# A change to a kernel

A Trainium2 kernel in raw Bass for eight cores. Each change is traced through the code before it is run; then its result is given, and at the end why.

## The inputs

From the reference program:

~~~python
D_MODEL = 1024
BATCH = 8
SEQ = 4096
DEPTH = 1
HEAD_DIM = 64
MIX_WIDTH = D_MODEL
ATTN_WIDTH = MIX_WIDTH // 2
SGU_WIDTH = MIX_WIDTH - ATTN_WIDTH
N_Q_HEADS = ATTN_WIDTH // HEAD_DIM
N_KV_HEADS = 2
Q_PER_KV = N_Q_HEADS // N_KV_HEADS
KV_WIDTH = N_KV_HEADS * HEAD_DIM
N_SGU_HEADS = 8
SGU_HEAD_DIM = SGU_WIDTH // N_SGU_HEADS
WINDOW = 128
BLOCK = 128
CHUNK = 128
NORM_EPS = 1e-5
NEG_INF = -1e30
SPLIT_SIZES = (ATTN_WIDTH, KV_WIDTH, KV_WIDTH, ATTN_WIDTH, SGU_WIDTH, SGU_WIDTH, SGU_WIDTH)
IN_WIDTH = sum(SPLIT_SIZES)
kernel_name = "hybrid_swa_sink_gmlp_parallel_heads"
def setup_inputs(seed: int = 0) -> dict:
    key = jax.random.key(seed)
    ks = jax.random.split(key, 12)
    f32 = jnp.float32
    x = jax.random.normal(ks[0], (BATCH, SEQ, D_MODEL), f32)
    norm_g = 1.0 + 0.02 * jax.random.normal(ks[1], (DEPTH, D_MODEL), f32)
    w_in = jax.random.normal(ks[2], (DEPTH, D_MODEL, IN_WIDTH), f32) * D_MODEL ** -0.5
    b_in = 0.02 * jax.random.normal(ks[3], (DEPTH, IN_WIDTH), f32)
    attn_sinks = 0.5 * jax.random.normal(ks[4], (DEPTH, N_Q_HEADS), f32)
    sgu_ln_g = 1.0 + 0.02 * jax.random.normal(ks[5], (DEPTH, SGU_WIDTH), f32)
    sgu_ln_b = 0.02 * jax.random.normal(ks[6], (DEPTH, SGU_WIDTH), f32)
    sgu_w = jax.random.normal(ks[7], (DEPTH, N_SGU_HEADS, CHUNK, CHUNK), f32) * CHUNK ** -0.5
    sgu_b = 1.0 + 0.02 * jax.random.normal(ks[8], (DEPTH, N_SGU_HEADS, CHUNK), f32)
    w_out = jax.random.normal(ks[9], (DEPTH, MIX_WIDTH, D_MODEL), f32) * MIX_WIDTH ** -0.5
    b_out = 0.02 * jax.random.normal(ks[10], (DEPTH, D_MODEL), f32)
    final_norm_g = 1.0 + 0.02 * jax.random.normal(ks[11], (D_MODEL,), f32)
    return {"x": x, "norm_g": norm_g, "w_in": w_in, "b_in": b_in,
            "attn_sinks": attn_sinks, "sgu_ln_g": sgu_ln_g, "sgu_ln_b": sgu_ln_b,
            "sgu_w": sgu_w, "sgu_b": sgu_b, "w_out": w_out, "b_out": b_out,
            "final_norm_g": final_norm_g}
~~~

## The kernel

This version passes the check below. Parts that the changes do not touch are left out, as marked.

~~~python
from contextlib import ExitStack
import itertools
import numpy as np
import ml_dtypes
import concourse.bass as bass
import concourse.mybir as mybir
from concourse.bass_utils import run_bass_kernel_spmd
F32 = mybir.dt.float32
BF16 = mybir.dt.bfloat16
AF = mybir.ActivationFunctionType
ALU = mybir.AluOpType
D = 1024
T = 4096
NCORES = 8
NT = T // 128
NS = T // 512
EPS = 1e-5
NCB = 22
CB_U, CB_VS, CB_ZS, CB_ZA, CB_Q, CB_K, CB_V = 0, 4, 8, 12, 16, 20, 21
PA_G, PA_BIAS, PA_ID, PA_W = 0, 8, 30, 94
PB_SINK, PB_LNB, PB_LNG, PB_BV, PB_MK, PB_MC, PB_W = 0, 4, 8, 12, 140, 332, 396
BLK_X, BLK_Y, BLK_Z = (0, 3), (1, 4), (2, 5)
S_BANK, V_BANK = 0, 4
POOL_W = ()
X1_BEHIND = (15, 16, 17, 18)
STIR = (24, 4)
LAST_PARTS = (512, 384, 128)
def build_program():
    nc = bass.Bass("TRN2", target_bir_lowering=False)
    def din(name, shape, dt=F32):
        return nc.dram_tensor(name, list(shape), dt, kind="ExternalInput").ap()
# ... lines 32 to 41 left out
    out_d = nc.dram_tensor("out", [T, D], F32, kind="ExternalOutput").ap()
    wout_v = wout_d.rearrange("(k p) c -> k p c", p=128)
    def x_rows(n):
        return x_d[n * 128:(n + 1) * 128, :]
    def out_rows(n):
        return out_d[n * 128:(n + 1) * 128, :]
    with ExitStack() as es:
        def sb(name, shape, dt):
            return es.enter_context(nc.sbuf_tensor(name, list(shape), dt))
        def sem(name):
            return es.enter_context(nc.semaphore(name))
        w_all = sb("w_all", [128, NCB, 8, 128], BF16)
        w_out = sb("w_out_bf", [128, 8, D], BF16)
        xa = sb("xa", [128, 4, D], F32)
        xe = sb("xe", [128, 4, D], F32)
# ... lines 57 to 66 left out
        PT = sb("PT", [128, 2, 1536], BF16)
        ET = sb("ET", [128, 2, 1536], BF16)
        LR = sb("LR", [128, 2, 512], F32)
# ... lines 70 to 75 left out
        WT = sb("WT_bf", [128, 8, 128], BF16)
# ... lines 77 to 80 left out
        gf = sb("gf_sb", [128, D], F32)
        nh = sb("neghalf", [128, 4], F32)
        eps_t = sb("eps_t", [128, 1], F32)
        dmy = sb("dmy", [128, 32], F32)
        st_ss = sb("st_ss", [128, 2, 4], F32)
        st_ms = sb("st_ms", [128, 2, 4], F32)
# ... lines 87 to 91 left out
        st_fs = sb("st_fs", [128, 4], F32)
        st_fm = sb("st_fm", [128, 4], F32)
        st_fr = sb("st_fr", [128, 4], F32)
        pp = es.enter_context(nc.psum_tensor("pp", [128, 8, 512], F32))
        gcol = pa[:, PA_G:PA_G + 8]
        bias_fm = pa[:, PA_BIAS:PA_BIAS + NCB]
        ident = pa[:, PA_ID:PA_W].bitcast(BF16)
        sinks = pb[:, PB_SINK:PB_SINK + 4]
        lnb, lng = pb[:, PB_LNB:PB_LNB + 4], pb[:, PB_LNG:PB_LNG + 4]
        bv_bc = pb[:, PB_BV:PB_BV + 128]
        mask6, mask_c = pb[:, PB_MK:PB_MC].bitcast(BF16), pb[:, PB_MC:PB_W].bitcast(BF16)
        mix32 = mixT[:].bitcast(F32).rearrange("p a b c -> p (a b c)")
        last_x, last_y = sgt[:, 0, :], sgt[:, 1, 0:LAST_PARTS[-1]]
        stage_wT = LR[:].rearrange("p a (h t) -> p (a h) t", t=128)
        full = [sem(f"full{b}") for b in range(8)]
        done = [sem(f"done{b}") for b in range(8)]
        s_sc, s_pv, s_et, s_ln, s_er = sem("s_sc"), sem("s_pv"), sem("s_et"), sem("s_ln"), sem("s_er")
        s_mk, s_fd, s_za, s_ma, s_ms = sem("s_mk"), sem("s_fd"), sem("s_za"), sem("s_ma"), sem("s_ms")
        s_uz, s_gv, s_bn, s_mv, s_ve, s_lr, s_vl = (sem(n) for n in ("s_uz", "s_gv", "s_bn", "s_mv", "s_ve", "s_lr", "s_vl"))
        s_sqx, s_msx, s_rsx, s_xna, s_xnd = (sem(n) for n in ("s_sqx", "s_msx", "s_rsx", "s_xna", "s_xnd"))
        s_bo, s_sqo, s_fm, s_fr, s_y, s_yd, s_yl = (sem(n) for n in ("s_bo", "s_sqo", "s_fm", "s_fr", "s_y", "s_yd", "s_yl"))
        s_wd, s_wp, s_init, s_zero, s_WT, s_es, s_cm = (sem(n) for n in ("s_wd", "s_wp", "s_init", "s_zero", "s_WT", "s_es", "s_cm"))
        s_gfm, s_root, s_end, s_lasty, s_bl = sem("s_gfm"), sem("s_root"), sem("s_end"), sem("s_lasty"), sem("s_bl")
        d_xa = [sem(f"d_xa{i}") for i in range(4)]
        d_xe = [sem(f"d_xe{i}") for i in range(4)]
        d_mx = [sem(f"d_mx{i}") for i in range(4)]
        d_xt = [sem(f"d_xt{i}") for i in range(4)]
        d_wo = [sem(f"d_wo{i}") for i in range(8)]
        d_pa, d_pb, d_bvs, d_wT, d_bsB, d_bout, d_gf = (sem(n) for n in ("d_pa", "d_pb", "d_bvs", "d_wT", "d_bsB", "d_bout", "d_gf"))
        d_o = [sem(f"d_o{i}") for i in range(4)]
        d_end, d_end0 = [sem(f"d_end{i}") for i in range(1, 5)], sem("d_end0")
        at, used = {}, [0] * 8
        def bank(b):
            return pp[:, b, :]
        def stage(cb):
            i = cb % 8
            return xe[:, i, :] if i < 4 else mix32[:, (i - 4) * D:(i - 3) * D]
        def landed(cb):
            i = cb % 8
            return (d_xe[i] if i < 4 else d_mx[i - 4]), 16 * (cb // 8 + 1)
        def converted(cb):
            if cb in POOL_W:
                return s_wp, POOL_W.index(cb) + 1
            return s_wd, cb + 1 - sum(p < cb for p in POOL_W)
        def wide(st, tt):
            return xT[:, st % 2, :, tt * 128:(tt + 1) * 128]
        def kslot(n):
            return (n // 4 % 3) * 4 + n % 4
        def rsx_of(st, tt):
            return 4 * st + tt + 1 if st < 2 else 7 + st
        def blk(i):
            return slice(i * 256, (i + 1) * 256)
        def tensor(e):
            issued = {"scores": 0, "products": 0}
            def banks_free(banks):
                for b in banks:
                    if used[b]:
                        e.wait_ge(done[b], used[b])
            def take(name, b):
                used[b] += 1
                at[name] = (b, used[b])
                if used[b] > 1:
                    e.wait_ge(done[b], used[b] - 1)
                if b < V_BANK and issued["scores"]:
                    e.wait_ge(s_et, issued["scores"])
                if V_BANK <= b < V_BANK + 2 and issued["products"]:
                    e.wait_ge(s_ma, issued["products"])
            def stir(count):
                for _ in range(count):
                    e.matmul(bank(0), lhsT=zsT[:, 0, 0:128], rhs=zsT[:, 0, :], start=True, stop=True)
# ... lines 162 to 172 left out
            def need_w(cb):
                s, v = converted(cb)
                e.wait_ge(s, v)
            def need_xT(st, tt):
                if st < 2:
                    b, k = at["T", st, tt]
                    e.wait_ge(done[b], k)
                else:
                    e.wait_ge(d_xt[tt], 16 * (st - 1))
            def fm(name, st, cb, b):
                take((name, st), b)
                for k in range(8):
                    i = e.matmul(bank(b), lhsT=w_all[:, cb, k, :], rhs=xT[:, st % 2, k, :], start=(k == 0), stop=(k == 7))
                i.then_inc(full[b], 1)
# ... lines 187 to 208 left out
            def vs(st, tt, b):
                take((f"vs{tt}", st), b)
                for k in range(8):
                    i = e.matmul(bank(b), lhsT=wide(st, tt)[:, k, :], rhs=w_all[:, CB_VS:CB_VS + 4, k, :], start=(k == 0), stop=(k == 7))
                i.then_inc(full[b], 1)
            def values(st, b):
                take(("v", st), b)
                for tt in range(4):
                    for k in range(8):
                        i = e.matmul(bank(b)[:, tt * 128:(tt + 1) * 128], lhsT=wide(st, tt)[:, k, :], rhs=w_all[:, CB_V, k, :],
                                     start=(k == 0 and tt == 0), stop=(k == 7), skip_group_check=True)
                i.then_inc(full[b], 1)
            def scores(n):
                st, j = n // 4, n % 4
                if n:
                    e.wait_ge(s_et, n)
                banks_free(range(S_BANK, S_BANK + 4))
                issued["scores"] += 1
                if j == 0:
                    for name in ("q0", "q1", "q2", "q3", "k"):
                        b, k = at[name, st]
                        e.wait_ge(done[b], k)
                cur, prev = kslot(n), kslot(n - 1) if n else kslot(n)
                def quarter(i, g, slot, qh, keys, part):
                    r, q0 = slice(g * 64, (g + 1) * 64), j * 128 + qh * 64
                    return e.matmul(pp[part * 64:(part + 1) * 64, S_BANK + i // 3 * 2 + i % 3 // 2, i % 3 % 2 * 256:(i % 3 % 2 + 1) * 256],
                                    lhsT=kT[r, slot, keys * 64:(keys + 1) * 64], rhs=qT[r, st % 2, :, q0:q0 + 64],
                                    start=True, stop=True, skip_group_check=True)
                def kind_z(g):
                    quarter(BLK_Z[g], g, cur, 0, 0, 0)
                    return quarter(BLK_Z[g], g, prev, 1, 1, 1)
                def kind_x(g):
                    quarter(BLK_X[g], g, cur, 1, 0, 0)
                    return quarter(BLK_X[g], g, cur, 1, 1, 1)
                def kind_y(g):
                    quarter(BLK_Y[g], g, prev, 0, 0, 0)
                    return quarter(BLK_Y[g], g, prev, 0, 1, 1)
                kind_x(0), kind_x(1)
                kind_y(0), kind_y(1)
                kind_z(0)
                kind_z(1).then_inc(s_sc, 1)
            def products(n):
                p2, cur, prev = n % 2, kslot(n), kslot(n - 1)
                banks_free((V_BANK, V_BANK + 1))
                issued["products"] += 1
                if n == 0:
                    e.wait_ge(s_mk, 1)
                else:
                    e.wait_ge(s_fd, 2 * n)
                    e.wait_ge(s_ma, n)
                if n % 4 == 0:
                    b, k = at["v", n // 4]
                    e.wait_ge(done[b], k)
                def half(qh, what, g):
                    return pp[g * 64:(g + 1) * 64, V_BANK + qh, what * 256:(what + 1) * 256]
                def weights(what, slot, r, g):
                    return ones64[r, :] if what else v_r[r, slot, g * 64:(g + 1) * 64]
                for what in range(1 if n else 2):
                    for kh, slot in ((0, cur), (1, prev)) if n else ((0, cur),):
                        r = slice(kh * 64, (kh + 1) * 64)
                        for g in range(2):
                            e.matmul(half(kh, what, g), lhsT=weights(what, slot, r, g), rhs=PT[r, p2, blk(BLK_Z[g])], start=what == 0,
                                     stop=False, skip_group_check=True)
                for what in range(2):
                    for qh, where, slot in ((1, BLK_X, cur), (0, BLK_Y, prev)) if n else ((1, BLK_X, cur),):
                        for g in range(2):
                            i = e.matmul(half(qh, what, g), lhsT=weights(what, slot, slice(0, 128), g),
                                         rhs=(ET if what and n else PT)[:, p2, blk(where[g])],
                                         start=n == 0 and what == 0, stop=True, skip_group_check=True)
                i.then_inc(s_pv, 1)
            def mix(st, jj, b):
                take((f"mix{jj}", st), b)
                if jj == 0:
                    e.wait_ge(s_vl, 4 * st + 4)
                for pc in range(4):
                    for hh in range(2):
                        i = e.matmul(bank(b)[hh * 64:(hh + 1) * 64, pc * 128:(pc + 1) * 128], lhsT=vln[:, pc, (2 * jj + hh) * 64:(2 * jj + hh + 1) * 64],
                                     rhs=WT[:, 2 * jj + hh, :], start=(pc == 0), stop=True, skip_group_check=True)
                i.then_inc(full[b], 1)
# ... lines 288 to 306 left out
            def half_out(n, hf, b):
                out(n, hf, b, 512 * hf, 512)
# ... lines 309 to 443 left out
            half_out(o, 1, 6)
            half_out(o + 1, 0, 0)
            mix(st, 1, 7)
            half_out(o + 1, 1, 6)
            scores(n + 2)
            products(n + 1)
            mix(st, 2, 7)
            half_out(o + 2, 0, 6)
            half_out(o + 2, 1, 0)
            mix(st, 3, 7)
            half_out(o + 3, 0, 6)
            scores(n + 3)
            products(n + 2)
            half_out(o + 3, 1, 7)
            half_out(n, 0, 0)
            half_out(n, 1, 6)
            products(n + 3)
            half_out(n + 1, 0, 7)
            half_out(n + 1, 1, 1)
            half_out(n + 2, 0, 2)
            half_out(n + 2, 1, 3)
            out(n + 3, 0, 0, 0, 512)
            out(n + 3, 1, 7, 512, 384)
            out(n + 3, 2, 6, 896, 128)
        def scalar(e):
            warmed = itertools.count(1)
            def warm(func):
                c = next(warmed)
                e.activation(out=dmy[:, c:c + 1], in_=dmy[:, 0:1], func=func)
            squared = {"x": 0, "o": 0, "last": None}
            def into_junk(which):
                if squared["last"]:
                    e.wait_ge(s_sqx if squared["last"] == "x" else s_sqo, squared[squared["last"]])
                squared[which] += 1
                squared["last"] = which
            def square_x(st, tt):
                e.wait_ge(d_xa[tt], 16 * (st + 1))
                into_junk("x")
                e.activation(out=junk[:], in_=xa[:, tt, :], func=AF.Square, accum_out=st_ss[:, st % 2, tt:tt + 1]).then_inc(s_sqx, 1)
            def scale_x(tt):
                e.wait_ge(s_rsx, rsx_of(0, tt))
                if tt == 3:
                    b, k = at["T", 0, 0]
                    e.wait_ge(full[b], k)
                e.activation(out=xn[:, tt % 3, :], in_=xa[:, tt, :], func=AF.Copy, scale=st_rs[:, 0, tt:tt + 1]).then_inc(s_xna, 1)
            def copy_T(st, tt):
                b, k = at["T", st, tt]
                e.wait_ge(full[b], k)
                e.activation(out=wide(st, tt), in_=bank(b).bitcast(BF16).rearrange("p (c t) -> p c t", c=8), func=AF.Copy).then_inc(done[b], 1)
            def fm(name, st, cb, dst, func):
                b, k = at[name, st]
                e.wait_ge(full[b], k)
                e.activation(out=dst, in_=bank(b), func=func, bias=bias_fm[:, cb:cb + 1]).then_inc(done[b], 1)
            def q(st, c):
                fm(f"q{c}", st, CB_Q + c, qT[:, st % 2, c, :], AF.Identity)
            def k(st):
                ks = (st % 3) * 4
                fm("k", st, CB_K, kT[:, ks:ks + 4, :].rearrange("p a b -> p (a b)"), AF.Identity)
            def gelu_u(st, c):
                if st:
                    e.wait_ge(s_ms, 4 * (st - 1) + c + 1)
                fm(f"u{c}", st, CB_U + c, uT[:, c, :], AF.Gelu)
            def gelu_vs(st, tt):
                b, k = at[f"vs{tt}", st]
                e.wait_ge(done[b], k)
                vb = tt
                e.activation(out=vs_f[:, vb, :], in_=vs_f[:, vb, :], func=AF.Gelu).then_inc(s_gv, 1)
            def silu_zs(st, c):
                if st:
                    e.wait_ge(s_uz, 4 * (st - 1) + c + 1)
                fm(f"zs{c}", st, CB_ZS + c, zsT[:, c, :], AF.Silu)
            def silu_za(st, c):
                if st and c == 0:
                    e.wait_ge(s_za, 4 * st)
                fm(f"za{c}", st, CB_ZA + c, zaT[:, c, :], AF.Silu)
            def exp_s(n):
                e.wait_ge(s_sc, n + 1)
                if n > 1:
                    e.wait_ge(s_pv, n - 1)
                e.activation(out=ET[:, n % 2, :].rearrange("p (g b) -> p g b", g=2),
                             in_=pp[:, S_BANK:S_BANK + 4, :].rearrange("p (g a) b -> p g (a b)", g=2)[:, :, 0:768], func=AF.Exp,
                             scale=0.125).then_inc(s_et, 1)
            def inverse(n):
                lb = n % 2
                e.wait_ge(s_pv, n + 1)
                if n > 1:
                    e.wait_ge(s_ma, n - 1)
                for c in range(4):
                    i = e.activation(out=LR[:, lb, c * 128:(c + 1) * 128].rearrange("p (h q) -> p h q", h=2),
                                     in_=pp[:, V_BANK:V_BANK + 2, 256 + c * 64:256 + (c + 1) * 64], func=AF.Ln, bias=esink[:, c:c + 1])
                i.then_inc(s_ln, 1)
                e.wait_ge(s_ln, n + 1)
                e.activation(out=LR[:, lb, :], in_=LR[:, lb, :], func=AF.Exp, scale=-1.0).then_inc(s_er, 1)
            def square_o(n, buf):
                for hf in range(2):
                    b, k = at[f"o{hf}", n]
                    e.wait_ge(done[b], k)
                into_junk("o")
                e.activation(out=junk[:], in_=buf[:, n % 4, :], func=AF.Square, accum_out=st_fs[:, n % 4:n % 4 + 1]).then_inc(s_sqo, 1)
            e.dma_start(out=pa[:], in_=pa_d).then_inc(d_pa, 16)
            e.wait_ge(s_init, 1)
# ... lines 545 to 575 left out
            e.wait_ge(d_pb, 16)
            e.activation(out=esink[:], in_=sinks, func=AF.Exp).then_inc(s_es, 1)
            q(0, 2)
            q(0, 3)
# ... lines 580 to 620 left out
            for st in range(1, NS - 1):
# ... lines 622 to 650 left out
                exp_s(n + 4)
                inverse(n + 3)
                square_o(o + 2, xe)
                warm(AF.Gelu)
                gelu_u(x1, 0)
                square_o(o + 3, xe)
                gelu_u(x1, 1)
                gelu_vs(x1, 0)
                gelu_u(x1, 2)
                gelu_vs(x1, 1)
                gelu_u(x1, 3)
                gelu_vs(x1, 2)
                gelu_vs(x1, 3)
                warm(AF.Silu)
                silu_zs(x1, 0)
                silu_zs(x1, 1)
                if more:
                    square_x(st + 3, 0)
                silu_zs(x1, 2)
                if more:
                    square_x(st + 3, 1)
                silu_zs(x1, 3)
                if more:
                    square_x(st + 3, 2)
                silu_za(x1, 0)
                silu_za(x1, 1)
                if more:
                    square_x(st + 3, 3)
                silu_za(x1, 2)
                silu_za(x1, 3)
            st, o = NS - 1, 4 * (NS - 2)
            n = 4 * st
            warm(AF.Exp)
            exp_s(n + 1)
            inverse(n)
            square_o(o, xe)
            exp_s(n + 2)
            inverse(n + 1)
            square_o(o + 1, xe)
            exp_s(n + 3)
            inverse(n + 2)
            square_o(o + 2, xe)
            square_o(o + 3, xe)
            inverse(n + 3)
            square_o(n, xa)
            tail_scalar(e, square_o)
        def root(e, s, sq, bias):
            e.activation(out=st_fr[:, s:s + 1], in_=sq, func=AF.Ln, scale=1.0 / D, bias=bias).then_inc(s_root, 1)
            e.wait_ge(s_root, 1)
            e.activation(out=st_fr[:, s:s + 1], in_=st_fr[:, s:s + 1], func=AF.Exp, scale=-0.5).then_inc(s_root, 1)
        LAST = NT - 1
        def tail_scalar(e, square_o):
            square_o(NT - 3, xa)
            square_o(NT - 2, xa)
            par = LAST % 2
            e.wait_ge(s_sqo, NT - 1)
            for i, (c0, width) in enumerate(((0, 512), (512, 384))):
                b, k = at[f"o{i}", LAST]
                e.wait_ge(done[b], k)
                e.activation(out=junk[:, c0:c0 + width], in_=xa[:, 3, c0:c0 + width], func=AF.Square,
                             accum_out=st_ms[:, par, i:i + 1]).then_inc(s_sqo, 1)
            e.wait_ge(s_gfm, 1)
            e.wait_ge(s_fr, NT - 2)
            e.activation(out=xa[:, 1, :], in_=xa[:, 1, :], func=AF.Copy, scale=st_fr[:, 1:2]).then_inc(s_yl, 1)
            e.wait_ge(s_sqo, NT + 1)
            e.wait_ge(s_end, 2)
            root(e, 3, st_ms[:, par, 1:2], st_fm[:, 3:4])
            e.wait_ge(s_gfm, 2)
            e.wait_ge(s_root, 2)
            e.activation(out=last_x, in_=last_x, func=AF.Copy, scale=st_fr[:, 3:4]).then_inc(s_yl, 1)
            e.wait_ge(s_yl, 2)
            e.dma_start(out=out_rows(LAST)[:, 0:512], in_=last_x).then_inc(d_end0, 16)
        def vector(e):
            def convert(cb):
                s, v = landed(cb)
                e.wait_ge(s, v)
                e.tensor_tensor(out=w_all[:, cb, :, :], in0=stage(cb).rearrange("p (k c) -> p k c", k=8),
                                in1=gcol.unsqueeze(2).to_broadcast([128, 8, 128]), op=ALU.mult).then_inc(s_wd, 1)
            def scale_x(st, tt):
                e.wait_ge(s_rsx, rsx_of(st, tt))
                if st:
                    ot, ow = (st, 0) if tt == 3 else (st - 1, tt or 3)
                    if ot > 1:
                        e.wait_ge(d_xt[ow], 16 * (ot - 1))
                    else:
                        b, k = at["T", ot, ow]
                        e.wait_ge(full[b], k)
                e.tensor_scalar(out=xn[:, tt % 3, :], in0=xa[:, tt, :], scalar1=st_rs[:, st % 2, tt:tt + 1], scalar2=None,
                                op0=ALU.mult).then_inc(s_xnd, 1)
            def copy_T(st, tt):
                b, k = at["T", st, tt]
                e.wait_ge(full[b], k)
                e.tensor_copy(out=wide(st, tt), in_=bank(b).bitcast(BF16).rearrange("p (c t) -> p c t", c=8)).then_inc(done[b], 1)
            def q(st, c):
                b, k = at[f"q{c}", st]
                e.wait_ge(full[b], k)
                e.tensor_scalar(out=qT[:, st % 2, c, :], in0=bank(b), scalar1=bias_fm[:, CB_Q + c:CB_Q + c + 1], scalar2=None,
                                op0=ALU.add).then_inc(done[b], 1)
            def v(st):
                b, k = at["v", st]
                ks = (st % 3) * 4
                e.wait_ge(full[b], k)
                e.tensor_tensor(out=v_r[:, ks:ks + 4, :], in0=bank(b).rearrange("p (a c) -> p a c", a=4),
                                in1=bv_bc.unsqueeze(1).to_broadcast([128, 4, 128]), op=ALU.add).then_inc(done[b], 1)
            def vs_bias(st, tt):
                b, k = at[f"vs{tt}", st]
                e.wait_ge(full[b], k)
                if st:
                    e.wait_ge(s_vl, 4 * st + tt - 3)
                e.tensor_tensor(out=vs_f[:, tt, :], in0=bank(b), in1=bvs[:], op=ALU.add).then_inc(done[b], 1)
            def vs_stats(st, tt):
                t = 4 * st + tt
                e.wait_ge(s_gv, t + 1)
                e.bn_stats(out=st_bn[:, t % 4, :], in_=vs_f[:, t % 4, :]).then_inc(s_bn, 1)
            def vs_aggr(st, tt):
                t = 4 * st + tt
                e.wait_ge(s_bn, t + 1)
                e.bn_aggr(out=st_mv[:, t % 4, :], in_=st_bn[:, t % 4, :]).then_inc(s_mv, 1)
            def vs_norm(st, tt):
                t = 4 * st + tt
                if st and tt == 0:
                    b, k = at["mix3", st - 1]
                    e.wait_ge(full[b], k)
                e.wait_ge(s_lr, t + 1)
                e.tensor_scalar(out=vln[:, tt, :], in0=vs_f[:, t % 4, :], scalar1=st_mv[:, t % 4, 0:1], scalar2=st_lr[:, t % 4:t % 4 + 1],
                                op0=ALU.subtract, op1=ALU.mult).then_inc(s_vl, 1)
            def gate(st, c):
                b, k = at[f"u{c}", st]
                e.wait_ge(done[b], k)
                b, k = at[f"zs{c}", st]
                e.wait_ge(done[b], k)
                e.tensor_tensor(out=uT[:, c, :], in0=uT[:, c, :], in1=zsT[:, c, :], op=ALU.mult).then_inc(s_uz, 1)
            def mixed(st, jj):
                b, k = at[f"mix{jj}", st]
                t = 4 * st + jj
                e.wait_ge(full[b], k)
                if t > 1:
                    e.wait_ge(s_ms, t - 1)
                e.scalar_tensor_tensor(out=sgt[:, jj % 2, :].rearrange("p (c t) -> p c t", c=4), in0=bank(b).rearrange("p (c t) -> p c t", c=4),
                                       scalar=lng[:, jj:jj + 1], in1=Cmat[:, jj, :].unsqueeze(1).to_broadcast([128, 4, 128]),
                                       op0=ALU.mult, op1=ALU.add).then_inc(done[b], 1)
            def mask(n):
                e.wait_ge(s_et, n + 1)
                if n > 1:
                    e.wait_ge(s_pv, n - 1)
                to, of = (t[:, n % 2, :].rearrange("p (i c q) -> p i c q", i=6, c=4) for t in (PT, ET))
                m = mask6.rearrange("p (i q) -> p i q", i=6).unsqueeze(2).to_broadcast([128, 6, 4, 64])
                e.tensor_tensor(out=to, in0=of, in1=m, op=ALU.mult).then_inc(s_mk, 1)
            def fold(n):
                e.wait_ge(s_mk, n + 1)
                for rows, where in ((slice(64, 128), BLK_X), (slice(0, 64), BLK_Y)):
                    to, z = (t[rows, n % 2, :].rearrange("p (i q) -> p i q", i=6) for t in (ET, PT))
                    pick, rest = (slice(w[0], w[1] + 1, w[1] - w[0]) for w in (where, BLK_Z))
                    e.tensor_tensor(out=to[:, pick], in0=z[:, pick], in1=z[:, rest], op=ALU.add).then_inc(s_fd, 1)
            def gated(n):
                st, j, lb = n // 4, n % 4, n % 2
                e.wait_ge(s_za, n + 1)
                if st > 1 and j == 0:
                    b, k = at["o1", 4 * (st - 2) + 3]
                    e.wait_ge(full[b], k)
                e.tensor_tensor(out=mixT[:, st % 2, 0:4, j * 128:(j + 1) * 128].rearrange("p c (h q) -> p h c q", h=2),
                                in0=pp[:, V_BANK:V_BANK + 2, 0:256].rearrange("p h (c q) -> p h c q", c=4),
                                in1=LR[:, lb, :].rearrange("p (c h q) -> p h c q", c=4, h=2), op=ALU.mult).then_inc(s_ma, 1)
            def residual(n, hf, buf, c0, width):
                b, k = at[f"o{hf}", n]
                if hf == 0 and n < NT - 4:
                    e.wait_ge(s_bo, n + 1)
                elif hf == 0:
                    e.wait_ge(s_bl, n - NT + 5)
                e.wait_ge(full[b], k)
                e.tensor_tensor(out=buf[:, n % 4, c0:c0 + width], in0=bank(b)[:, 0:width], in1=buf[:, n % 4, c0:c0 + width],
                                op=ALU.add).then_inc(done[b], 1)
            def halves(n, hf):
                residual(n, hf, xe if n < NT - 4 else xa, 512 * hf, 512)
            def with_bias(n):
                if n < NT - 4:
                    e.wait_ge(d_xe[n % 4], 48 + 16 * (n // 4 + 1))
                    if n == 0:
                        e.wait_ge(d_bout, 16)
                    e.tensor_tensor(out=xe[:, n % 4, :], in0=xe[:, n % 4, :], in1=bout[:], op=ALU.add).then_inc(s_bo, 1)
                else:
                    e.wait_ge(s_xnd, 3 + n - 4)
                    e.tensor_tensor(out=xa[:, n % 4, :], in0=xa[:, n % 4, :], in1=bout[:], op=ALU.add).then_inc(s_bl, 1)
            def normed(n):
                if n == 0:
                    e.wait_ge(d_gf, 16)
                e.wait_ge(s_fr, n + 1)
                e.scalar_tensor_tensor(out=xe[:, n % 4, :], in0=xe[:, n % 4, :], scalar=st_fr[:, n % 4:n % 4 + 1], in1=gf[:],
                                       op0=ALU.mult, op1=ALU.mult).then_inc(s_y, 1)
            def normed_last(n):
                e.wait_ge(s_fr, n + 1)
                e.scalar_tensor_tensor(out=xa[:, n % 4, :], in0=xa[:, n % 4, :], scalar=st_fr[:, n % 4:n % 4 + 1], in1=gf[:],
                                       op0=ALU.mult, op1=ALU.mult).then_inc(s_yd, 1)
            def gates(n):
                if n == 0:
                    for c in range(4):
                        b, k = at[f"za{c}", 0]
                        e.wait_ge(done[b], k)
                e.wait_ge(s_er, n + 1)
                e.tensor_tensor(out=LR[:, n % 2, :].rearrange("p (c q) -> p c q", c=4), in0=LR[:, n % 2, :].rearrange("p (c q) -> p c q", c=4),
                                in1=zaT[:, :, n * 128:(n + 1) * 128], op=ALU.mult).then_inc(s_za, 1)
            def WT_bf():
                e.wait_ge(d_wT, 16)
                e.wait_ge(d_pb, 16)
                e.tensor_tensor(out=WT[:], in0=stage_wT, in1=mask_c.unsqueeze(1).to_broadcast([128, 8, 128]), op=ALU.mult).then_inc(s_WT, 1)
            def Cmat_of():
                b, k = at["cmat"]
                e.wait_ge(d_bsB, 16)
                e.wait_ge(full[b], k)
                for jj in range(4):
                    i = e.scalar_tensor_tensor(out=Cmat[:, jj, :], in0=bank(b)[:, jj * 128:(jj + 1) * 128], scalar=lnb[:, jj:jj + 1],
                                               in1=Cmat[:, jj, :], op0=ALU.mult, op1=ALU.add)
                i.then_inc(done[b], 1)
            e.memset(zsT[:, 0, :], 0.0).then_inc(s_zero, 1)
            e.wait_ge(d_pa, 16)
# ... lines 866 to 955 left out
            gate(1, 3)
            with_bias(2)
            for st in range(1, NS - 1):
                n, o, x1 = 4 * st, 4 * (st - 1), st + 1
                def early(tt):
                    if st + 2 < NS:
                        scale_x(st + 2, tt)
                    else:
                        with_bias(n + 4 + tt)
                q(x1, 0)
                if st == 1:
                    mask(n)
                    fold(n)
                mask(n + 1)
                fold(n + 1)
                mixed(st, 0)
                if st > 1:
                    early(0)
                gated(n)
                halves(o, 0)
                if st > 1:
# ... lines 977 to 1032 left out
                vs_aggr(x1, 3)
                with_bias(n)
                vs_norm(x1, 3)
                gate(x1, 0)
                gate(x1, 1)
                with_bias(n + 1)
                gate(x1, 2)
                with_bias(n + 2)
                gate(x1, 3)
                with_bias(n + 3)
            st, o = NS - 1, 4 * (NS - 2)
            n = 4 * st
            halves(o, 0)
            mask(n + 1)
            fold(n + 1)
            mixed(st, 0)
            halves(o, 1)
            gated(n)
            halves(o + 1, 0)
            mixed(st, 1)
            halves(o + 1, 1)
            mask(n + 2)
            fold(n + 2)
            gated(n + 1)
            mixed(st, 2)
            halves(o + 2, 0)
            normed(o)
            halves(o + 2, 1)
            mixed(st, 3)
            halves(o + 3, 0)
            mask(n + 3)
            fold(n + 3)
            normed(o + 1)
            gated(n + 2)
            halves(o + 3, 1)
            halves(n, 0)
            normed(o + 2)
            halves(n, 1)
            halves(n + 1, 0)
            normed(o + 3)
            halves(n + 1, 1)
            gated(n + 3)
            halves(n + 2, 0)
            normed_last(n)
            halves(n + 2, 1)
            residual(n + 3, 0, xa, 0, 512)
            residual(n + 3, 1, xa, 512, 384)
            par = LAST % 2
            b, k = at["o2", LAST]
            width = LAST_PARTS[2]
            e.wait_ge(full[b], k)
            e.wait_ge(s_ms, NT)
            e.tensor_tensor(out=last_y, in0=bank(b)[:, 0:width], in1=xa[:, 3, D - width:], op=ALU.add).then_inc(s_lasty, 1)
            e.tensor_tensor(out=bank(b)[:, 0:width], in0=bank(b)[:, 0:width], in1=xa[:, 3, D - width:], op=ALU.add).then_inc(s_lasty, 1)
            e.wait_ge(s_lasty, 2)
            e.scalar_tensor_tensor(out=bank(b)[:, width:2 * width], in0=bank(b)[:, 0:width], scalar=1.0 / D, in1=last_y, op0=ALU.mult,
                                   op1=ALU.mult, accum_out=st_ms[:, par, 2:3]).then_inc(s_lasty, 1)
            e.wait_ge(s_sqo, NT + 1)
            e.tensor_scalar(out=st_fm[:, 3:4], in0=st_ms[:, par, 0:1], scalar1=1.0 / D, scalar2=EPS, op0=ALU.mult, op1=ALU.add).then_inc(s_end, 1)
            e.wait_ge(s_end, 1)
            e.wait_ge(s_lasty, 3)
            e.tensor_tensor(out=st_fm[:, 3:4], in0=st_fm[:, 3:4], in1=st_ms[:, par, 2:3], op=ALU.add).then_inc(s_end, 1)
            normed_last(n + 2)
            e.wait_ge(s_root, 2)
            e.scalar_tensor_tensor(out=xa[:, 3, 512:D - width], in0=xa[:, 3, 512:D - width], scalar=st_fr[:, 3:4], in1=gf[:, 512:D - width],
                                   op0=ALU.mult, op1=ALU.mult).then_inc(s_yd, 1)
            e.scalar_tensor_tensor(out=xa[:, 3, D - width:], in0=bank(b)[:, 0:width], scalar=st_fr[:, 3:4], in1=gf[:, D - width:],
                                   op0=ALU.mult, op1=ALU.mult).then_inc(s_yd, 1)
        def gpsimd(e):
            def rstd_x(st, a, b):
                e.wait_ge(s_sqx, 4 * st + b)
                par, k = st % 2, rsx_of(st, a)
                e.tensor_scalar(out=st_ms[:, par, a:b], in0=st_ss[:, par, a:b], scalar1=1.0 / D, scalar2=EPS, op0=ALU.mult,
                                op1=ALU.add).then_inc(s_msx, 1)
                e.wait_ge(s_msx, k)
                e.tensor_tensor(out=st_rs[:, par, a:b], in0=st_ms[:, par, a:b], in1=nh[:, 0:b - a], op=ALU.pow).then_inc(s_rsx, 1)
            def rstd_vs(st, tt):
                t = 4 * st + tt
# ... lines 1111 to 1115 left out
                e.tensor_tensor(out=st_lr[:, v:v + 1], in0=st_ve[:, v:v + 1], in1=nh[:, 0:1], op=ALU.pow).then_inc(s_lr, 1)
            def rstd_o(n):
                s = n % 4
                e.wait_ge(s_sqo, n + 1)
                e.tensor_scalar(out=st_fm[:, s:s + 1], in0=st_fs[:, s:s + 1], scalar1=1.0 / D, scalar2=EPS, op0=ALU.mult,
                                op1=ALU.add).then_inc(s_fm, 1)
                e.wait_ge(s_fm, n + 1)
                e.tensor_tensor(out=st_fr[:, s:s + 1], in0=st_fm[:, s:s + 1], in1=nh[:, 0:1], op=ALU.pow).then_inc(s_fr, 1)
            def sgu(st, jj):
                b, k = at[f"mix{jj}", st]
                if st > 1 and jj == 0:
                    ob, ok = at["o1", 4 * (st - 2) + 3]
                    e.wait_ge(full[ob], ok)
                e.wait_ge(s_uz, 4 * st + jj + 1)
                e.wait_ge(done[b], k)
                e.tensor_tensor(out=mixT[:, st % 2, 4 + jj, :], in0=sgt[:, jj % 2, :], in1=uT[:, jj, :], op=ALU.mult).then_inc(s_ms, 1)
            def gates(n):
                st, j, lb = n // 4, n % 4, n % 2
                if j == 0:
                    for c in range(4):
                        b, k = at[f"za{c}", st]
                        e.wait_ge(done[b], k)
                e.wait_ge(s_er, n + 1)
                e.tensor_tensor(out=LR[:, lb, :].rearrange("p (c q) -> p c q", c=4), in0=LR[:, lb, :].rearrange("p (c q) -> p c q", c=4),
                                in1=zaT[:, :, j * 128:(j + 1) * 128], op=ALU.mult).then_inc(s_za, 1)
            def load_w_out(k):
                e.dma_start(out=w_out[:, k, :], in_=wout_v[k]).then_inc(d_wo[k], 16)
# ... lines 1143 to 1190 left out
                rstd_vs(x1, 0)
                rstd_vs(x1, 1)
                rstd_vs(x1, 2)
                rstd_vs(x1, 3)
            st, o = NS - 1, 4 * (NS - 2)
            n = 4 * st
            gates(n)
            sgu(st, 0)
            sgu(st, 1)
            gates(n + 1)
            rstd_o(o)
            sgu(st, 2)
            sgu(st, 3)
            rstd_o(o + 1)
            gates(n + 2)
            rstd_o(o + 2)
            rstd_o(o + 3)
            gates(n + 3)
            rstd_o(n)
            rstd_o(n + 1)
            e.tensor_tensor(out=xa[:, 1, :], in0=xa[:, 1, :], in1=gf[:], op=ALU.mult).then_inc(s_gfm, 1)
            b, k = at["o0", LAST]
            e.wait_ge(done[b], k)
            e.wait_ge(s_ms, NT)
            e.tensor_tensor(out=last_x, in0=xa[:, 3, 0:512], in1=gf[:, 0:512], op=ALU.mult).then_inc(s_gfm, 1)
            rstd_o(n + 2)
        def sync(e):
            def load_x(st, tt):
                if st:
                    s, v = (s_xnd, tt + 1) if st == 1 and tt < 2 else (s_xna, tt - 1) if st == 1 else (s_xnd, 3 + 4 * (st - 2) + tt)
                    e.wait_ge(s, v)
                e.dma_start(out=xa[:, tt, :], in_=x_rows(4 * st + tt)).then_inc(d_xa[tt], 16)
            def load_w(cb):
                if cb >= 8:
                    s, v = converted(cb - 8)
                    e.wait_ge(s, v)
                e.dma_start(out=stage(cb), in_=win_d[cb]).then_inc(landed(cb)[0], 16)
            def load_xe(n):
                s = n % 4
                if n < 4:
                    c, v = converted(16 + s)
                    e.wait_ge(c, v)
                else:
                    e.wait_ge(d_o[s], 16 * (n // 4))
                e.dma_start(out=xe[:, s, :], in_=x_rows(n)).then_inc(d_xe[s], 16)
            def turn(st, tt):
                if tt == 0:
                    b, k = at["v" if st == 2 else "za3", st - 2]
                    e.wait_ge(full[b], k)
                e.wait_ge(s_xnd, 3 + 4 * (st - 1) + tt)
                e.dma_start_transpose(out=wide(st, tt), in_=xn[:, tt % 3, :]).then_inc(d_xt[tt], 16)
            def store(n):
                e.wait_ge(s_y, n + 1)
                e.dma_start(out=out_rows(n), in_=xe[:, n % 4, :]).then_inc(d_o[n % 4], 16)
            for tt in range(4):
                load_x(0, tt)
# ... lines 1247 to 1263 left out
            load_xe(3)
            e.dma_start(out=gf[:], in_=gf_d).then_inc(d_gf, 16)
            for tt in range(4):
                turn(2, tt)
                load_x(3, tt)
            for st in range(1, NS - 1):
                n, o = 4 * st, 4 * (st - 1)
                if st + 2 < NS:
                    for tt in range(4):
                        turn(st + 2, tt)
                        if st + 3 < NS:
                            load_x(st + 3, tt)
                store(o)
                store(o + 1)
                load_xe(n)
                store(o + 2)
                load_xe(n + 1)
                store(o + 3)
                load_xe(n + 2)
                load_xe(n + 3)
            o, n = 4 * (NS - 2), 4 * (NS - 1)
            store(o)
            store(o + 1)
            store(o + 2)
            store(o + 3)
            e.wait_ge(s_yd, 1)
            e.dma_start(out=out_rows(n), in_=xa[:, 0, :]).then_inc(d_end[0], 16)
            e.wait_ge(s_yl, 1)
            e.dma_start(out=out_rows(n + 1), in_=xa[:, 1, :]).then_inc(d_end[1], 16)
            e.wait_ge(s_yd, 2)
            e.dma_start(out=out_rows(n + 2), in_=xa[:, 2, :]).then_inc(d_end[2], 16)
            e.wait_ge(s_yd, 4)
            e.dma_start(out=out_rows(LAST)[:, 512:], in_=xa[:, 3, 512:]).then_inc(d_end[3], 16)
            for s in range(4):
                e.wait_ge(d_o[s], 16 * (NS - 1))
                e.wait_ge(d_end[s], 16)
            e.wait_ge(d_end0, 16)
        with nc.Block() as block:
            block.tensor(tensor)
            block.scalar(scalar)
            block.vector(vector)
            block.gpsimd(gpsimd)
            block.sync(sync)
    return nc
def _host_layout(inp):
    w_in = np.asarray(inp["w_in"])[0]
    b_in = np.asarray(inp["b_in"])[0]
# ... lines 1311 to 1326 left out
    def words(m):
        return np.ascontiguousarray(m.astype(ml_dtypes.bfloat16)).view(f32)
# ... lines 1329 to 1337 left out
_NC_CACHE = {}
# ... lines 1339 to 1353 left out
~~~

## The check

Each version is built for the chip and then run in the instruction-level simulator with its race detector on. The run must end, and the outputs must be finite and agree with the reference within bounds. A version can fail by a data race, a semaphore race, a deadlock, NaN or inf, wrong values, a read of memory that it has not written, or a refusal by the build. The simulator fills memory that was never written with NaN and refuses most reads of bytes that still belong to an earlier tile. The race detector takes semaphore waits and drains, with what follows from them, as order. Queue order serves between TensorE's matmuls and transposes, except in the row-tile case below; on another engine it does not order a compute instruction's write after an earlier compute instruction's read, whatever the distance. It also counts as data races, when nothing orders them, two engines on one PSUM bank and 32-partition quadrant, reads included; two matmuls from different row tiles of one tiling mode into one bank and quadrant; and two Pool instructions in which different Q7 cores both read or both write the same 16 partitions, the cores being counted from each operand's start partition. A wait on an engine's compute instruction covers its earlier compute instructions. Most reads of SBUF or PSUM bytes last written under another tensor's name are refused, padding included.

## Change 1, to the kernel above

~~~diff
--- before.py
+++ after.py
@@ -450,15 +450,15 @@
             mix(st, 2, 7)
             half_out(o + 2, 0, 6)
             half_out(o + 2, 1, 0)
+            half_out(o + 3, 0, 6)
             mix(st, 3, 7)
-            half_out(o + 3, 0, 6)
             scores(n + 3)
             products(n + 2)
             half_out(o + 3, 1, 7)
             half_out(n, 0, 0)
             half_out(n, 1, 6)
+            half_out(n + 1, 0, 7)
             products(n + 3)
-            half_out(n + 1, 0, 7)
             half_out(n + 1, 1, 1)
             half_out(n + 2, 0, 2)
             half_out(n + 2, 1, 3)
@@ -657,24 +657,32 @@
                 gelu_u(x1, 1)
                 gelu_vs(x1, 0)
                 gelu_u(x1, 2)
+                if st == 1:
+                    square_x(st + 3, 0)
                 gelu_vs(x1, 1)
                 gelu_u(x1, 3)
+                if st == 1:
+                    square_x(st + 3, 1)
                 gelu_vs(x1, 2)
+                if st == 1:
+                    square_x(st + 3, 2)
                 gelu_vs(x1, 3)
                 warm(AF.Silu)
                 silu_zs(x1, 0)
                 silu_zs(x1, 1)
-                if more:
+                if st == 1:
+                    square_x(st + 3, 3)
+                elif more:
                     square_x(st + 3, 0)
                 silu_zs(x1, 2)
-                if more:
+                if more and st > 1:
                     square_x(st + 3, 1)
                 silu_zs(x1, 3)
-                if more:
+                if more and st > 1:
                     square_x(st + 3, 2)
                 silu_za(x1, 0)
                 silu_za(x1, 1)
-                if more:
+                if more and st > 1:
                     square_x(st + 3, 3)
                 silu_za(x1, 2)
                 silu_za(x1, 3)
@@ -687,36 +695,43 @@
             exp_s(n + 2)
             inverse(n + 1)
             square_o(o + 1, xe)
+            square_o(o + 2, xe)
             exp_s(n + 3)
             inverse(n + 2)
-            square_o(o + 2, xe)
             square_o(o + 3, xe)
             inverse(n + 3)
             square_o(n, xa)
             tail_scalar(e, square_o)
-        def root(e, s, sq, bias):
-            e.activation(out=st_fr[:, s:s + 1], in_=sq, func=AF.Ln, scale=1.0 / D, bias=bias).then_inc(s_root, 1)
-            e.wait_ge(s_root, 1)
-            e.activation(out=st_fr[:, s:s + 1], in_=st_fr[:, s:s + 1], func=AF.Exp, scale=-0.5).then_inc(s_root, 1)
         LAST = NT - 1
         def tail_scalar(e, square_o):
-            square_o(NT - 3, xa)
-            square_o(NT - 2, xa)
+            def root(s, sq, bias, count):
+                e.wait_ge(s_y, NT - 8 + s + 1)
+                e.activation(out=st_fr[:, s:s + 1], in_=sq, func=AF.Ln, scale=1.0 / D, bias=bias).then_inc(s_root, 1)
+                e.wait_ge(s_root, 2 * count - 1)
+                e.activation(out=st_fr[:, s:s + 1], in_=st_fr[:, s:s + 1], func=AF.Exp, scale=-0.5).then_inc(s_root, 1)
             par = LAST % 2
-            e.wait_ge(s_sqo, NT - 1)
-            for i, (c0, width) in enumerate(((0, 512), (512, 384))):
+            def square_last(i, c0, width):
                 b, k = at[f"o{i}", LAST]
                 e.wait_ge(done[b], k)
+                if i == 0:
+                    e.wait_ge(s_sqo, NT - 1)
                 e.activation(out=junk[:, c0:c0 + width], in_=xa[:, 3, c0:c0 + width], func=AF.Square,
                              accum_out=st_ms[:, par, i:i + 1]).then_inc(s_sqo, 1)
+            for s in range(3):
+                if s:
+                    square_o(NT - 4 + s, xa)
+                e.wait_ge(s_sqo, NT - 3 + s)
+                root(s, st_fs[:, s:s + 1], eps_t[:, 0:1], s + 1)
+            square_last(0, 0, 512)
             e.wait_ge(s_gfm, 1)
-            e.wait_ge(s_fr, NT - 2)
-            e.activation(out=xa[:, 1, :], in_=xa[:, 1, :], func=AF.Copy, scale=st_fr[:, 1:2]).then_inc(s_yl, 1)
+            e.wait_ge(s_root, 6)
+            e.activation(out=xa[:, 2, 512:], in_=xa[:, 2, 512:], func=AF.Copy, scale=st_fr[:, 2:3]).then_inc(s_yl, 1)
+            square_last(1, 512, 384)
             e.wait_ge(s_sqo, NT + 1)
             e.wait_ge(s_end, 2)
-            root(e, 3, st_ms[:, par, 1:2], st_fm[:, 3:4])
+            root(3, st_ms[:, par, 1:2], st_fm[:, 3:4], 4)
             e.wait_ge(s_gfm, 2)
-            e.wait_ge(s_root, 2)
+            e.wait_ge(s_root, 8)
             e.activation(out=last_x, in_=last_x, func=AF.Copy, scale=st_fr[:, 3:4]).then_inc(s_yl, 1)
             e.wait_ge(s_yl, 2)
             e.dma_start(out=out_rows(LAST)[:, 0:512], in_=last_x).then_inc(d_end0, 16)
@@ -837,9 +852,10 @@
                 e.wait_ge(s_fr, n + 1)
                 e.scalar_tensor_tensor(out=xe[:, n % 4, :], in0=xe[:, n % 4, :], scalar=st_fr[:, n % 4:n % 4 + 1], in1=gf[:],
                                        op0=ALU.mult, op1=ALU.mult).then_inc(s_y, 1)
-            def normed_last(n):
-                e.wait_ge(s_fr, n + 1)
-                e.scalar_tensor_tensor(out=xa[:, n % 4, :], in0=xa[:, n % 4, :], scalar=st_fr[:, n % 4:n % 4 + 1], in1=gf[:],
+            def normed_last(n, width):
+                s = n % 4
+                e.wait_ge(s_root, 2 * s + 2)
+                e.scalar_tensor_tensor(out=xa[:, s, 0:width], in0=xa[:, s, 0:width], scalar=st_fr[:, s:s + 1], in1=gf[:, 0:width],
                                        op0=ALU.mult, op1=ALU.mult).then_inc(s_yd, 1)
             def gates(n):
                 if n == 0:
@@ -962,8 +978,8 @@
                         scale_x(st + 2, tt)
                     else:
                         with_bias(n + 4 + tt)
-                q(x1, 0)
-                if st == 1:
+                if st == 1:
+                    q(x1, 0)
                     mask(n)
                     fold(n)
                 mask(n + 1)
@@ -1039,6 +1055,8 @@
                 gate(x1, 2)
                 with_bias(n + 2)
                 gate(x1, 3)
+                if st + 2 < NS:
+                    q(st + 2, 0)
                 with_bias(n + 3)
             st, o = NS - 1, 4 * (NS - 2)
             n = 4 * st
@@ -1053,29 +1071,31 @@
             halves(o + 1, 1)
             mask(n + 2)
             fold(n + 2)
+            halves(o + 2, 0)
+            mixed(st, 2)
             gated(n + 1)
-            mixed(st, 2)
-            halves(o + 2, 0)
+            halves(o + 2, 1)
             normed(o)
-            halves(o + 2, 1)
+            halves(o + 3, 0)
             mixed(st, 3)
-            halves(o + 3, 0)
             mask(n + 3)
             fold(n + 3)
+            halves(o + 3, 1)
+            gated(n + 2)
             normed(o + 1)
-            gated(n + 2)
-            halves(o + 3, 1)
             halves(n, 0)
+            halves(n, 1)
             normed(o + 2)
-            halves(n, 1)
             halves(n + 1, 0)
             normed(o + 3)
             halves(n + 1, 1)
             gated(n + 3)
+            normed_last(n, D)
             halves(n + 2, 0)
-            normed_last(n)
+            normed_last(n + 1, D)
             halves(n + 2, 1)
             residual(n + 3, 0, xa, 0, 512)
+            normed_last(n + 2, 512)
             residual(n + 3, 1, xa, 512, 384)
             par = LAST % 2
             b, k = at["o2", LAST]
@@ -1092,8 +1112,7 @@
             e.wait_ge(s_end, 1)
             e.wait_ge(s_lasty, 3)
             e.tensor_tensor(out=st_fm[:, 3:4], in0=st_fm[:, 3:4], in1=st_ms[:, par, 2:3], op=ALU.add).then_inc(s_end, 1)
-            normed_last(n + 2)
-            e.wait_ge(s_root, 2)
+            e.wait_ge(s_root, 8)
             e.scalar_tensor_tensor(out=xa[:, 3, 512:D - width], in0=xa[:, 3, 512:D - width], scalar=st_fr[:, 3:4], in1=gf[:, 512:D - width],
                                    op0=ALU.mult, op1=ALU.mult).then_inc(s_yd, 1)
             e.scalar_tensor_tensor(out=xa[:, 3, D - width:], in0=bank(b)[:, 0:width], scalar=st_fr[:, 3:4], in1=gf[:, D - width:],
@@ -1197,23 +1216,22 @@
             gates(n)
             sgu(st, 0)
             sgu(st, 1)
+            rstd_o(o)
             gates(n + 1)
-            rstd_o(o)
             sgu(st, 2)
+            rstd_o(o + 1)
+            rstd_o(o + 2)
             sgu(st, 3)
-            rstd_o(o + 1)
             gates(n + 2)
-            rstd_o(o + 2)
             rstd_o(o + 3)
             gates(n + 3)
-            rstd_o(n)
-            rstd_o(n + 1)
-            e.tensor_tensor(out=xa[:, 1, :], in0=xa[:, 1, :], in1=gf[:], op=ALU.mult).then_inc(s_gfm, 1)
+            b, k = at["o1", NT - 2]
+            e.wait_ge(done[b], k)
+            e.tensor_tensor(out=xa[:, 2, 512:], in0=xa[:, 2, 512:], in1=gf[:, 512:], op=ALU.mult).then_inc(s_gfm, 1)
             b, k = at["o0", LAST]
             e.wait_ge(done[b], k)
             e.wait_ge(s_ms, NT)
             e.tensor_tensor(out=last_x, in0=xa[:, 3, 0:512], in1=gf[:, 0:512], op=ALU.mult).then_inc(s_gfm, 1)
-            rstd_o(n + 2)
         def sync(e):
             def load_x(st, tt):
                 if st:
@@ -1273,8 +1291,11 @@
                         turn(st + 2, tt)
                         if st + 3 < NS:
                             load_x(st + 3, tt)
-                store(o)
-                store(o + 1)
+                        if st == 1 and tt in (0, 2):
+                            store(o + tt // 2)
+                if st > 1:
+                    store(o)
+                    store(o + 1)
                 load_xe(n)
                 store(o + 2)
                 load_xe(n + 1)
@@ -1288,11 +1309,12 @@
             store(o + 3)
             e.wait_ge(s_yd, 1)
             e.dma_start(out=out_rows(n), in_=xa[:, 0, :]).then_inc(d_end[0], 16)
+            e.wait_ge(s_yd, 2)
+            e.dma_start(out=out_rows(n + 1), in_=xa[:, 1, :]).then_inc(d_end[1], 16)
+            e.wait_ge(s_yd, 3)
             e.wait_ge(s_yl, 1)
-            e.dma_start(out=out_rows(n + 1), in_=xa[:, 1, :]).then_inc(d_end[1], 16)
-            e.wait_ge(s_yd, 2)
             e.dma_start(out=out_rows(n + 2), in_=xa[:, 2, :]).then_inc(d_end[2], 16)
-            e.wait_ge(s_yd, 4)
+            e.wait_ge(s_yd, 5)
             e.dma_start(out=out_rows(LAST)[:, 512:], in_=xa[:, 3, 512:]).then_inc(d_end[3], 16)
             for s in range(4):
                 e.wait_ge(d_o[s], 16 * (NS - 1))
~~~

### Trace

**Step 1, the hunks in order.**
- TensorE tail: `half_out(o + 3, 0, 6)` moves before `mix(st, 3, 7)`, and `half_out(n + 1, 0, 7)` before `products(n + 3)`. Banks 6, 7, 4, 5.
- ScalarE loop: for `st == 1` the four `square_x(4, tt)` move earlier among the gelus. `xa`, `junk`, `st_ss`, `s_sqx`.
- ScalarE tail: `square_o(o + 2)` precedes `exp_s(n + 3)`. `root` now also serves rows 28..30, with `s_root` reaching 8 and a wait on `s_y`. The Copy moves from `xa[:, 1, :]` to `xa[:, 2, 512:]`.
- VectorE: `normed_last(n, width)` waits on `s_root`. `q(x1, 0)` becomes `q(st + 2, 0)` at the end of the previous trip. The tail is reordered, and rows 28, 29 and half of 30 are normed on VectorE.
- GpSimd tail: `rstd_o(n)`, `rstd_o(n + 1)`, `rstd_o(n + 2)` are removed. The gf product moves to `xa[:, 2, 512:]` behind `done` of `("o1", NT - 2)`.
- SyncE: for `st == 1` two stores go between loads. The final `s_yd` counts become 1, 2, 3, 5.

**Step 2, TensorE tail order.** Here st = 7, n = 28, o = 24. `half_out(27, 0, 6)` needs bank 6 freed by `halves(26, 0)`. VectorE issues that after `fold(30)` and before `mixed(7, 2)`, so it does not need mix3. mix3 on bank 7 needs `mixed(7, 2)`, whose mix2 was issued earlier. `half_out(29, 0, 7)` needs bank 7 freed by `halves(27, 1)`, which VectorE issues before `gated(30)`. `products(31)` needs `s_ma` 31 from `gated(30)` and `fold(31)`; neither depends on `half_out(29, 0)`. The waits inside `out` are left out. No cycle appears in the printed part.

**Step 3, ScalarE and Pool in the tail.** Does `square_o(26)` before `exp_s(31)` close a loop? It needs `halves(26, 1)`, which follows `gated(29)`. That needs `gates(29)`, hence `inverse(29)` and `rstd_o(24)`; both ScalarE producers are earlier. `mask(31)` comes later on VectorE than `halves(26, 1)`. Then `gates(30)` sits behind `rstd_o(26)`, whose `square_o(26)` precedes `inverse(30)`. The chain moves.

**Step 4, the `q` move.** Trip 1 does `q(2, 0)` at its start and `q(3, 0)` at its end; trip 5 ends with `q(7, 0)`; trip 6 does none since 8 is not below 8. Each of 2..7 occurs once. The TensorE lines placing `q0` are partly left out, so its slot there cannot be checked. VectorE waits on `full[b]` of that matmul, and only `with_bias(n + 3)` is behind it.

**Step 5, the st = 1 squares and stores.** SyncE issues turn(3,0), load_x(4,0), store(0), turn(3,1), load_x(4,1), turn(3,2), load_x(4,2), store(1), turn(3,3), load_x(4,3). ScalarE `square_x(4, 1)` and `square_x(4, 2)` therefore sit behind `normed(0)`, and `square_x(4, 3)` behind `normed(1)`. Those need `square_o(0)` and `square_o(1)`, and the printed `square_o(o + 2, xe)` already precedes the gelus. The VectorE place of `normed(0)` and `normed(1)` is left out, so this stays open without being a finding.

**Step 6, `st_fr` and `st_fs` in the tail.** `root(s)` waits `s_y >= 25 + s`. `normed(24 + s)` raises `s_y` to that value and is the last reader of column s; its own `s_fr` wait covers Pool's write. For s = 3, 28 is reached by `normed(27)`. `square_o(28)` overwrites `st_fs` column 0, read by Pool's `rstd_o(24)`. It waits on `done` of `halves(28, *)`, and VectorE had passed `s_fr >= 26` in `normed(25)` before those. `square_o(29)` and `square_o(30)` follow `normed(27)` through `halves(29, 1)` and `halves(30, *)`. Columns 1 and 2 are ordered.

**Step 7, counts.** `s_sqo` is 29, 30, 31 after `square_o(28..30)`, matching `e.wait_ge(s_sqo, NT - 3 + s)`. The two last squares give 32 and 33, matching `NT + 1`. `s_root` is 2, 4, 6, 8 after the four roots, matching `2 * s + 2`, 6 and 8. `s_yd`: rows 28, 29, half of 30, then two pieces of row 31, which is 5. `s_yl` is 1 for half of row 30, then 2 for `last_x`. These agree.

**Step 8, VectorE against the squares.** `normed_last(30, 512)` rewrites `xa[:, 2, 0:512]`, which `square_o(30)` reads. Its `s_root >= 6` follows `root(2)`, which waited for `s_sqo` 31. Rows 28 and 29 are covered the same way by `s_root` 2 and 4.

**Step 9, Pool on row 30.** The new lines are
`b, k = at["o1", NT - 2]`, `e.wait_ge(done[b], k)`, then `e.tensor_tensor(out=xa[:, 2, 512:], in0=xa[:, 2, 512:], in1=gf[:, 512:], op=ALU.mult)`.
This rewrites columns 512..1023 of `xa` slot 2 in place. Who else touches them? VectorE's `halves(30, 1)` writes them, and `done` covers that. ScalarE's `square_o(30, xa)` reads `buf[:, n % 4, :]`, all 1024 columns of slot 2, after waiting on the same `done` for `o0` and `o1`.

Is Pool ordered after that read? The removed code ran `rstd_o(n + 1)` first, whose `e.wait_ge(s_sqo, n + 1)` evaluates to 30 for row 29. It therefore ordered Pool's rewrite of slot 1 behind `square_o(29)`. That wait left with the removed block.

Pool's last waits on other engines before the product are `s_sqo` 28 in `rstd_o(27)`, `s_er` 32 from `inverse(31)` in `gates(31)`, and this `done`. On ScalarE `inverse(31)` comes before `square_o(28)`, so it does not cover `square_o(30)`.

Transitively, VectorE's `halves(30, 1)` follows `normed_last(29)`, whose `s_root >= 4` covers `root(1)` and `square_o(29)`. ScalarE issues `square_o(30)` after `root(1)`, so nothing covers it.

Could the reverse order exist, with the square after the product? `square_o(30)` waits only `done` and the junk count, not `s_gfm`. Both instructions are released by the same increment. The Trainium skill describes engines as parallel processors, ordered only by semaphores. The Pool write and the ScalarE read of `xa[:, 2, 512:]` are therefore unordered.

**Step 10, remaining Pool and ScalarE lines.** The `last_x` product only reads `xa[:, 3, 0:512]`, alongside another read in `square_last(0, 0, 512)`, which is harmless. It writes `sgt` after `s_ms` NT. The ScalarE Copy on `xa[:, 2, 512:]` waits `s_gfm` 1 and `s_root` 6, so it is ordered after the product and the scale. All operands are in SBUF for Pool and legal.

**Step 11, weighing.** The missing order in step 9 holds on every schedule, because no printed wait joins the two accesses. If the product came first the sum of squares would also be wrong, but the unordered pair itself is what the detector should report. The open points in steps 2, 4 and 5 are only possibilities. The forecast is a data race on `xa` slot 2, columns 512 and up, between GpSimd's gf product and ScalarE's `square_o(30)`.

Verdict before the run: it fails with a data race (chance of passing: 4 in 100).

### Result

The version failed with a data race.

~~~text
RaceCondition: Single-core race (core 0)
READ(xa) without proper synchronization with prior op WRITE(xa) which is Pool instruction #225, but this READ is only synchronized with Pool instructions through #224.
Prior Instruction I-7105 :  PL TensorTensor out=[dt.float32@xa_set+2560:[[4096, 128], [1, 512]]] in=[dt.float32@xa_set+2560:[[4096, 128], [1, 512]], dt.float32@gf_sb_set+512:[[1024, 128], [1, 512]]] op=AluOpType.mult  update:S[s_gfm]++1
Current Instruction I-5348 : ACT Activation out=[dt.bfloat16@junk_set:[[1024, 128], [1, 1024]], dt.float32@st_fs_set+2:[[4, 128], [1, 1]]] in=[dt.float32@xa_set+2048:[[4096, 128], [1, 1024]], 0, 1, 0] func=ActivationFunctionType.Square  update:S[s_sqo]++1
~~~

## Trying a fix

Step 9 found this fault. Pool instruction #225, I-7105, is the gf product rewriting `xa[:, 2, 512:]` (offset 2560, 512 columns, `s_gfm`). I-5348 is ScalarE's `square_o(30)`, reading all 1024 columns from offset 2048 into `st_fs` column 2. Pool must wait for `s_sqo` 31.

~~~diff
--- before.py
+++ after.py
@@ -1228,4 +1228,5 @@
             b, k = at["o1", NT - 2]
             e.wait_ge(done[b], k)
+            e.wait_ge(s_sqo, NT - 1)
             e.tensor_tensor(out=xa[:, 2, 512:], in0=xa[:, 2, 512:], in1=gf[:, 512:], op=ALU.mult).then_inc(s_gfm, 1)
             b, k = at["o0", LAST]
~~~

`s_sqo` reaches 31 only when `square_o(30)` has finished, so the product can no longer overtake its read. No loop appears: that square needs `s_root` and `done` counts that no later Pool line feeds, and ScalarE waits for `s_gfm` 1 only afterwards. The later increments 32 and 33 come after the counted ones on ScalarE. The reported instructions lie near the end, so little remains; a hidden race in the last row is the main risk. Chance of passing: 90 in 100.

The patched version passed the check.

The pass confirms that waiting for `s_sqo` 31 closes the race and builds no deadlock in the simulator; the patched version was not run on a chip. The patch cures the fault. It gives up the overlap of the gf product with `square_o(30)`, which an in-place rewrite cannot have. The `done` wait before it is now implied and harmless. The printed tail shows no second place to mend.

## Why change 1 failed

The deciding rule is the check's: between engines only semaphore waits and drains, with what follows from them, count as order. The Trainium skill's overview has the chip's engines run in parallel and synchronize only through semaphores. Before the change, the `s_sqo` wait of 30 in `rstd_o(n + 1)` kept the product on `xa[:, 1, :]` behind `square_o(29)`.

A chip is exposed too: if the product ran first, the sum of squares would include gf. Not run.

The trace in hindsight. The forecast was right, and step 9 decided it. Recounted and confirmed: `s_sqo` 29, 30, 31, then 32 and 33; `s_root` to 8; `s_y` 25 to 28; `s_yd` 5; `q(2, 0)` to `q(7, 0)` once each.

Two details were stated too broadly. In step 1 only three of the four squares move among the gelus: `square_x(4, 3)` comes after `silu_zs(x1, 1)`. In step 4 "only `with_bias(n + 3)` is behind it" holds only within the trip: the next trip's VectorE lines wait behind `q(st + 2, 0)` too. Neither touches the verdict.

Steps 2, 4 and 5 left doubts on left-out lines: the waits inside `out`, the TensorE place of `q0`, and the VectorE place of `normed(0)` and `normed(1)`. The patched version keeps those reorderings and passed, so they neither hang nor race in the simulator.

To carry over. When a tail change removes a block such as `rstd_o` ahead of an in-place product on another engine, list the waits it carried, and check that the rewrite is still ordered after every other engine's read of those columns, not merely after the write both wait for.
